# A change to a kernel

A Trainium2 kernel in raw Bass. Each change is traced through the code before it is run; then its result is given, and at the end why.

## The inputs

From the reference program:

~~~python
D_MODEL = 2048
BATCH = 1
SEQ = 256
DEPTH = 2
GRID_W = 64
CTX_LEN = 256
HEAD_DIM = 128
N_Q_HEADS = 8
N_KV_HEADS = 2
Q_PER_KV = N_Q_HEADS // N_KV_HEADS
ATTN_W = N_Q_HEADS * HEAD_DIM
KV_W = N_KV_HEADS * HEAD_DIM
Q_BLOCK = 128
ATTN_SCALE = HEAD_DIM ** -0.5
ROPE_THETA = 10000.0
AXIS_DIM = HEAD_DIM // 2
N_FREQ = AXIS_DIM // 2
CONV_CH = 1024
CONV_WIDTH = 31
CHUNK = 128
SGU_W = D_MODEL
SGU_GROUPS = 8
SGU_GW = SGU_W // SGU_GROUPS
EV_SPLITS = [KV_W, 2 * KV_W, 2 * KV_W + ATTN_W, 2 * KV_W + 2 * ATTN_W,
             2 * KV_W + 2 * ATTN_W + 2 * CONV_CH]
EV_IN = 2 * KV_W + 2 * ATTN_W + 3 * CONV_CH
EV_MIX = ATTN_W + CONV_CH
OD_IN = 3 * SGU_W
N_EVEN = (DEPTH + 1) // 2
N_ODD = DEPTH // 2
EPS = 1e-6
_first_inputs = first_inputs
_narrow_inputs = first_inputs
DEPTH_2 = 1
ATTN_HEADS = 8
ATTN_HEAD_DIM = 128
ATTN_WIDTH = ATTN_HEADS * ATTN_HEAD_DIM
SSM_WIDTH = D_MODEL // 4
SSM_GROUP = 16
SSM_GROUPS = SSM_WIDTH // SSM_GROUP
SSM_STATE = 64
DT_MIN = 1e-3
def setup_inputs(seed=0):
    out = dict(first_inputs(seed))
    for name, value in second_inputs(seed + 1).items():
        if name != "x":
            out[name + "_2"] = value
    return out
def setup_inputs(seed=0):
    import zlib
    import numpy as np
    out = dict(_drawn_inputs(seed))
    spreads = {}
    factors = {'b_ada_2': 8.0,
     'norm1_w_2': 8.0,
     'b_forget_2': 8.0,
     'q_norm_w_2': 8.0,
     'k_norm_w_2': 8.0,
     'ssm_A_re_2': 64.0,
     'ssm_A_im_2': 64.0,
     'ssm_log_dt_2': 64.0,
     'ssm_B_re_2': 64.0,
     'ssm_B_im_2': 64.0,
     'ssm_C_re_2': 64.0,
     'ssm_C_im_2': 64.0,
     'ssm_D_2': 8.0,
     'w_glu_2': 8.0,
     'b_glu_2': 8.0,
     'w_ssm_up_2': 3.148,
     'norm2_w_2': 8.0,
     'w_peer_q_2': 4.836,
     'peer_sub_keys_2': 4.858,
     'peer_u_2': 5.439,
     'peer_v_2': 4.847}
    for name, (base, spread) in spreads.items():
        noise = np.random.default_rng([zlib.crc32(name.encode()), seed]).standard_normal(out[name].shape)
        drawn = base * np.exp(spread * noise) if base else spread * noise
        out[name] = __import__('jax').numpy.asarray(drawn.astype(out[name].dtype))
    for name, factor in factors.items():
        out[name] = (out[name] * factor).astype(out[name].dtype)
    return out
~~~

## The kernel

This version passes the check below. Parts that the changes do not touch are left out, as marked.

~~~python
from contextlib import ExitStack
import concourse.bass as bass
from concourse import mybir
from concourse.alu_op_type import AluOpType as ALU
import numpy as np
F32 = mybir.dt.float32
U32 = mybir.dt.uint32
ACT = mybir.ActivationFunctionType
AX = mybir.AxisListType.X
P = 128
TOK = 256
D = 2048
DT = D // P
EPS = 1e-6
CHUNK = 2048
SLOTS = 4
HEADS = 8
HD = 128
KV = 2
CONV_T = 8
CONV_W = 31
PADW = TOK + CONV_W - 1
SEL = 16
NSLOT = HEADS * SEL
# ... lines 25 to 32 stand in the diff
LATE_FROM = 104
FREED = 32
V_ON_PE = [4 + 5 * i for i in range(8)]
EARLY_DENSE = {8: 0, 12: 1, 16: 2, 20: 3, 24: 4, 28: 5, 25: 6, 29: 7}
PAIRS = P // 2
BSLOTS = 3
FIRST_OUT = NSLOT + 48
DENSE_OUT = 2 * NSLOT - 8
HALF = D // 2
NEG = -1e30
LOWEST = -3.0e38
_hi = float(np.float32(np.floor(2 * np.pi * 2.0 ** 8) / 2.0 ** 8))
_mid = float(np.floor((2 * np.pi - _hi) * 2.0 ** 20) / 2.0 ** 20)
TURN = (_hi, _mid, 2 * np.pi - _hi - _mid)
HALF_TURN = 3.1415925
LN2 = float(np.log(2.0))
LN2_HI = float(np.floor(LN2 * 2.0 ** 14) / 2.0 ** 14)
ROUND = 1.5 * 2.0 ** 23
PIECES = ((0, 4), (4, 4), (8, 4), (12, 3), (15, 1))
FIRST = 14
STREAM = [("first", 16, 1), ("ev", 15, 1), ("kv", 4, 1), ("ez", 9, 1), ("zb", 6, 1), ("ev_out", 16, 1), ("od", 16, 1), ("wv", 16, 1), ("oz", 16, 1), ("od_out", 16, 1), ("w_in", 20, 1), ("v2", 8, 1),
          ("fill0", 1, 1),
          ("glu", 1, 4), ("fill1", 3, 1), ("up0", 1, 4), ("fill2", 1, 1), ("up1", 1, 4), ("fill3", 1, 1), ("up2", 1, 4),
          ("fill4", 1, 1), ("up3", 1, 4), ("fill5", 1, 1), ("attn_up", 8, 2), ("gates", 24, 1), ("w_out", 16, 1), ("peer_q", 16, 1)]
# ... lines 57 to 96 left out
for _n, _w in (("ident", 128), ("ones", 128), ("rot", 128), ("cos", TOK), ("sin", TOK), ("mask", 2 * TOK),
# ... lines 98 to 112 left out
def constants():
# ... lines 114 to 117 left out
    put("ident", np.eye(P))
# ... lines 119 to 129 left out
    put("cos", np.cos(ang))
    put("sin", np.sin(ang))
    qpos = np.arange(2)[None, :, None] * P + np.arange(P)[:, None, None]
    put("mask", np.where(np.arange(TOK)[None, None, :] <= qpos, 0.0, NEG).reshape(P, -1))
    put("halves", np.arange(P)[:, None] // 64 == np.arange(2)[None, :])
    put("iota", np.arange(16.0)[None, :])
    put("iota_keys", np.arange(float(P))[None, :])
    put("head_col", np.arange(33)[None, :] == 1)
    rows = np.arange(P)[:, None]
    put("both_heads", (rows < 2 * HEADS) & (rows % HEADS == np.arange(HEADS)[None, :]))
    put("fold", rows % 32 == np.arange(2 * HEADS)[None, :])
    put("upper", rows < HEADS)
    put("lower", (rows >= HEADS) & (rows < 2 * HEADS))
    put("minus_lower", -1.0 * ((rows >= HEADS) & (rows < 2 * HEADS)))
    return t
def on_pe(n):
    return n in TURN_EARLY or n in TURN_LATE
PE_ROWS = [n for n in range(2 * NSLOT) if on_pe(n)]
def pe_rows_before(n):
    return sum(on_pe(m) for m in range(n))
def dve_rows_before(n):
    return n - pe_rows_before(n)
RING_ROWS = [4 + (NCHUNK + i) % SLOTS for i in range(SLOTS)]
ROW_SLOT, ROW_COUNT, ROW_BEFORE = [], [], []
# ... lines 154 to 160 stand in the diff
def v_on_dve_before(n):
    return n - sum(m < n for m in V_ON_PE)
V_SLOT, V_COUNT, V_BEFORE = [], [], []
for _n in range(2 * NSLOT):
    _last = {_s: max([_m for _m in range(_n) if V_SLOT[_m] == _s], default=-1)
             for _s in range(VSLOTS + (LATE_SLOTS if _n >= LATE_FROM else 0))}
    _slot = min(_last, key=lambda a: _last[a])
    V_BEFORE.append(_last[_slot] if _last[_slot] >= 0 else None)
    V_COUNT.append(V_SLOT.count(_slot) + 1)
    V_SLOT.append(_slot)
def build(nc, xT, ctxT, consts, conds, conds_by_row, vecs, weights, first, ada, keysT, wsT, bs, peer_u, v_rows, v_blocks, out):
    x_kept = nc.dram_tensor("x_kept", (P, 2 * D), F32).ap()
    with ExitStack() as ctx:
        def sb(name, shape, dt=F32):
            return ctx.enter_context(nc.sbuf_tensor(name, shape, dt))
        def sem(name):
            return ctx.enter_context(nc.semaphore(name))
        x = sb("x", [P, DT, TOK])
        x_at = nc.sbuf_base - 4 * DT * TOK
        h = sb("h", [P, DT, TOK])
        proj = sb("proj", [P, 48, TOK])
        ring = sb("ring", [P, SLOTS, CHUNK])
        ring_at = nc.sbuf_base - 4 * SLOTS * CHUNK
        aring = sb("aring", [P, SLOTS, CHUNK])
# ... lines 185 to 188 left out
        vec = sb("vec", [P, D])
# ... lines 190 to 193 left out
        small = sb("small", [P, 192])
        powers = sb("powers", [P, 8, 2, 16])
        seeds = sb("seeds", [P, 2, 16, 16])
        dots = sb("dots", [P, 2, 2, P])
        head_rows = dots[:, :, :, :].rearrange("p a b c -> p a (b c)")
        mix = [nc.alloc_sbuf_tensor_at(f"mix{k}", [P, P // FREED, P, FREED], F32, offset=at) for k, at in enumerate((x_at, ring_at))]
        M = ctx.enter_context(nc.psum_tensor("M", [P, 2048], F32))
        G = [ctx.enter_context(nc.psum_tensor(f"G{i}", [P, 512], F32)) for i in range(2)]
        B6 = ctx.enter_context(nc.psum_tensor("B6", [P, 512], F32))
        B7 = ctx.enter_context(nc.psum_tensor("B7", [P, 512], F32))
        O = [B6, B7]
# ... lines 205 to 207 left out
        def V(name):
            a, w = VEC[name]
            return vec[:, a:a + w]
        def mod(name):
            return mods[:, 16 * MOD[name]:16 * MOD[name] + 16]
        def flat(ap):
            return ap.rearrange("p a b -> p (a b)")
# ... lines 215 to 218 left out
        ident, ones = C("ident"), C("ones")
        def first_bank(e):
            if e < 4:
                return G[e // 2][:, (e % 2) * TOK:(e % 2 + 1) * TOK]
            if e < 12:
                return M[:, (e - 4) * TOK:(e - 3) * TOK]
            return O[(e - 12) // 2][:, (e % 2) * TOK:(e % 2 + 1) * TOK]
# ... lines 226 to 235 left out
        eps = small[:, 8:9]
# ... lines 237 to 246 left out
        gate_weight_sums = [[seeds[:, :, :, :].rearrange("p a b c -> p (a b c)"), dots[:, :, :, :].rearrange("p a b c -> p (a b c)"),
                             cst[:, 384:896], cst[:, 896:1408]],
                            [flat(proj[:, 12 + 2 * k:14 + 2 * k, :]) for k in range(4)]]
        middle_in = {"od": (h, half_sums), "gates": (h, gate_sums), "gates_late": (h, gate_sums),
                     "od_out": (proj[:, 16:32, :], sums_at(0)), "w_out": (proj[:, 0:16, :], sums_at(16))}
        late_squares = flat(proj[:, 32:48, :])
        def weight_sums(name, i):
            if name in ("gates", "gates_late"):
                return gate_weight_sums[i % 2]
            return [sq[:, (i % 2) * D + 512 * k:(i % 2) * D + 512 * (k + 1)] for k in range(4)]
        spare_bank = G[1 - UNIT0["oz"] % 2]
        seven_banks = [M[:, 512 * i:512 * (i + 1)] for i in range(4)] + [B6[:, :], B7[:, :], spare_bank[:, :]]
        middle_banks = {name: seven_banks[0:6] + [G[1 - middle_unit(name) % 2][:, :]] for name in MIDDLE}
        v_tok = [flat(proj[:, 8 * tk:8 * tk + 8, :]) for tk in range(2)]
        v_sums, v_mean, v_std = small[:, 176:184], small[:, 184:186], small[:, 186:188]
        w_re, w_im, tmp4 = proj[:, 36:40, :], proj[:, 40:44, :], proj[:, 44:48, :]
        z_re, z_im = sq[:, 2048:3072], sq[:, 3072:4096]
        scores = [flat(proj[:, 16:24, :]), flat(proj[:, 40:48, :])]
        keys = flat(proj[:, 24:32, :])
        picks = flat(proj[:, 38:39, :]).bitcast(U32)
        gate_w = flat(proj[:, 39:40, :])
        chosen = seeds[:, :, :, :].rearrange("p a b c -> p (a b c)")
        chosen_at = lambda s, tk: chosen[:, s * 256 + tk * P:s * 256 + (tk + 1) * P]
        kept = cst[:, 256:1024]
        kept_idx = lambda s, n: kept[:, (n // P) * 256 + s * P + n % P:(n // P) * 256 + s * P + n % P + 1]
        kept_coef = kept[:, 512:768]
        hot = [vec[:, :].rearrange("p (b s n) -> p b s n", b=2, s=2),
               flat(proj[:, 40:48, :]).rearrange("p (b s n) -> p b s n", b=2, s=2)]
# ... lines 275 to 280 stand in the diff
            late = pe_rows_before(2 * NSLOT) - pe_rows_before(NSLOT + SEL)
            i = pe_rows_before(n) - pe_rows_before(NSLOT + SEL)
            return range(P // 4 * i // late, P // 4 * (i + 1) // late)
        def u_slot(n):
            s = ROW_SLOT[n]
            return vec[:, :] if s == 8 else (aring[:, s, :] if s < 4 else ring[:, s - 4, :])
        turned_row = acc[:, 1, :]
        diag = lambda i: proj[:, 37, (i % 2) * P:(i % 2 + 1) * P]
        h_late = tiles(sq[:, 0:D], DT)
        cond_in = [sem(f"cond_in{i}") for i in range(3)]
        consts_in, vecs_in, ctx_in = sem("consts_in"), sem("vecs_in"), sem("ctx_in")
        x_in = [sem(f"x_in{k}") for k in range(4)]
        shift_done, ctx_scaled = sem("shift_done"), sem("ctx_scaled")
        tables_ready, ssm_c, ssm_taken = sem("tables_ready"), sem("ssm_c"), sem("ssm_taken")
        spatial_in, keys_in = sem("spatial_in"), sem("keys_in")
        w_in = [sem(f"w_in{s}") for s in range(SLOTS)]
        ada_in = [sem(f"ada_in{s}") for s in range(FIRST_SLOTS)]
        unit_done, unit_evac = sem("unit_done"), sem("unit_evac")
        ada_used, scale_done, cond_ready = sem("ada_used"), sem("scale_done"), sem("cond_ready")
        first_scaled, first_done = sem("first_scaled"), sem("first_done")
        dve_step = sem("dve_step")
        sum_in, sum_done, std_ready = sem("sum_in"), sem("sum_done"), sem("std_ready")
        folded, var_in = sem("folded"), sem("var_in")
        group_sums, group_sums_kept = sem("group_sums"), sem("group_sums_kept")
        h_scaled, h_ready, hc_ready = sem("h_scaled"), sem("h_ready"), sem("hc_ready")
        head_sq, head_sums, head_std = sem("head_sq"), sem("head_sums"), sem("head_std")
        head_inv, head_spread, head_used = sem("head_inv"), sem("head_spread"), sem("head_used")
        rot_in, rot_done, qk_ready = sem("rot_in"), sem("rot_done"), sem("qk_ready")
        v_turned, v_ready = sem("v_turned"), sem("v_ready")
        s_done, nmax_ready, exp_done, p_ready = sem("s_done"), sem("nmax_ready"), sem("exp_done"), sem("p_ready")
# ... lines 311 to 329 left out
        picked, dot_done, gelu_done, coef_ready, v_added = (sem("picked"), sem("dot_done"), sem("gelu_done"),
                                                            sem("coef_ready"), sem("v_added"))
        row_turned, row_kept, row_dotted, diag_read = (sem("row_turned"), sem("row_kept"), sem("row_dotted"), sem("diag_read"))
        h_kept = sem("h_kept")
        diag_made, v_summed, first_half_done = sem("diag_made"), sem("v_summed"), sem("first_half_done")
        turned, turned_kept = sem("turned"), sem("turned_kept")
        hot_far, hot_near, hot_weighed = sem("hot_far"), sem("hot_near"), sem("hot_weighed")
        hot_marked = sem("hot_marked")
        spread, mix_in, block_used = sem("spread"), sem("mix_in"), sem("block_used")
# ... lines 339 to 343 left out
        def _(sp):
# ... lines 345 to 375 left out
            for j in range(PAIRS):
# ... lines 377 to 381 left out
                if j == FREED // 2 + BSLOTS:
                    sp.wait_ge(x_stored, 16)
                    sp.dma_start(x_tok, x_kept).then_inc(x_back, 16)
            for i, (part, tk) in enumerate(((0, 0), (1, 0), (1, 1), (0, 1))):
                sp.wait_ge(out_ready, i + 1)
                sp.dma_start(out[tk * P:(tk + 1) * P, part * HALF:(part + 1) * HALF],
                             x_tok[:, tk * D + part * HALF:tk * D + (part + 1) * HALF]).then_inc(stored, 16)
            sp.wait_ge(stored, 64)
        @block.gpsimd
        def _(pool):
# ... lines 392 to 425 left out
            for n in range(2 * NSLOT):
# ... lines 427 to 431 left out
                if before is not None and on_pe(before):
# ... lines 433 to 450 left out
        def _(pe):
            unit_bank = lambda u: G[u % 2]
# ... lines 453 to 535 left out
            def head_rows_spread(n, row=0):
                heads_n[1] += 1
                pe.wait_ge(head_inv, heads_n[1])
                for i in range(2):
                    for c in range(n // 2):
                        at = 32 * c + i
                        mm = nc.tensor.matmul(M[:, 512 * c + i * TOK:512 * c + (i + 1) * TOK],
                                              lhsT=ident[32 * c:32 * c + 32, at:at + 1].to_broadcast([32, P]),
# ... lines 544 to 553 left out
            def attention(base, nk, q_of, k_of, v_of, pt, extra, between={}, copying={}):
# ... lines 555 to 569 left out
                for hh in range(HEADS):
# ... lines 571 to 575 left out
                    for kt in range(nk):
                        for qt in range(2):
                            mm = nc.tensor.transpose(M[:, 1024 + kt * 256 + qt * P:1024 + kt * 256 + (qt + 1) * P],
                                                     att[:, qt * w + kt * P:qt * w + (kt + 1) * P], ident)
# ... lines 580 to 585 left out
                    for kt in range(nk):
                        mm = nc.tensor.matmul(O[hh % 2][:, 0:TOK], lhsT=v_of(hh, kt),
# ... lines 588 to 653 left out
            for g in range(KV):
                for kt in range(4):
                    mm = nc.tensor.transpose(M[:, 1024 + kt * 256 + g * P:1024 + kt * 256 + (g + 1) * P],
                                             kv_vals[:, g, kt * P:(kt + 1) * P], ident)
# ... lines 658 to 666 left out
            def ez_and_mean():
                ez(6)
                pe.wait_ge(unit_evac, UNIT0["ez"] + 7)
                feature_sum(flat(proj[:, 8:16, :]), CONV_T, bank=G[1])
# ... lines 671 to 673 left out
            def zb_and_variance():
                zb(2)
                pe.wait_ge(unit_evac, UNIT0["ez"] + 9)
                feature_sum(flat(proj[:, 16:24, :]), CONV_T, bank=G[1])
# ... lines 678 to 687 left out
            def by_sevens(name, rhs, sums, banks, c, i, k, n_waits):
# ... lines 689 to 694 left out
                for n, (tokens, columns) in enumerate(products):
                    for signal, value in n_waits.get(n, ()):
# ... lines 697 to 703 left out
            def middle_by_sevens(name):
# ... lines 705 to 717 left out
                for f in range(8):
                    for tk in range(2):
                        mm = nc.tensor.transpose(M[:, f * TOK + tk * P:f * TOK + (tk + 1) * P],
                                                 out[2 * tk + f // 4][:, f % 4 * P:(f % 4 + 1) * P], ident)
# ... lines 722 to 774 left out
            for t in range(DT):
                c, at = t % 4, VEC["w_f"][0] + 16 * t
                mm = nc.tensor.matmul(B7[32 * c:32 * c + 32, 0:TOK], lhsT=vec[:, at:at + 32], rhs=h[:, t, :],
# ... lines 778 to 782 left out
            def turn_b():
                pe.wait_ge(ssm_bc, 1)
                for n in range(8):
                    mm = nc.tensor.transpose(M[:, n * P:(n + 1) * P], att[:, n * P:(n + 1) * P], ident)
# ... lines 787 to 831 left out
            values_by_token(0, G)
# ... lines 833 to 867 left out
            for t in range(DT):
                mm = nc.tensor.matmul(M[:, t * P:(t + 1) * P], lhsT=mod("gate3")[:, t:t + 1].to_broadcast([P, P]), rhs=ident,
# ... lines 870 to 872 left out
            def turn_to_tokens(src, n):
                b = n % 4
                half = (b % 2) * 1024
                if n >= 2:
                    pe.wait_ge(ht_copied, n - 1)
                for j in range(8):
                    t, c = (b % 2) * 8 + j, b // 2
                    mm = nc.tensor.transpose(M[:, half + j * P:half + (j + 1) * P], src[:, t, c * P:(c + 1) * P], ident)
                mm.then_inc(ht_done, 1)
            def key_scores(r):
                if r == 0:
                    pe.wait_ge(keys_in, 16)
                pe.wait_ge(unit_evac, UNIT0["peer_q"] + r + 1)
                if r >= 2:
                    pe.wait_ge(sc_copied, r - 1)
                for half in range(2):
                    mm = nc.tensor.matmul(O[r % 2][:, half * P:(half + 1) * P], lhsT=proj[:, r, half * P:(half + 1) * P],
                                          rhs=keys[:, r * P:(r + 1) * P], start=True, stop=True)
                mm.then_inc(sc_done, 1)
            dense("peer_q", [h], count=1, fresh=3)
            pe.wait_ge(g3_ready, 1)
            for r in range(1, 16):
                dense("peer_q", [h], first=r, count=1)
                key_scores(r - 1)
                if r <= 8:
                    turn_to_tokens(h if r <= 4 else x, r - 1)
            key_scores(15)
# ... lines 900 to 913 stand in the diff
                if n >= 2:
                    pe.wait_ge(mix_in, n - 1)
                far, near = hot[tk][:, g % 2, 0, :], hot[tk][:, g % 2, 1, :]
                for k in range(4):
                    mm = nc.tensor.matmul(G[n % 2][:, k * P:(k + 1) * P], lhsT=far[:, k * P:(k + 1) * P],
                                          rhs=near[:, k * P:(k + 1) * P], start=True, stop=True)
                mm.then_inc(spread, 1)
            def turn_and_dot(n):
                k, tk = pe_rows_before(n), n // NSLOT
                pe.wait_ge(u_in[ROW_SLOT[n]], 16 * ROW_COUNT[n])
                for half in range(2):
                    if k > 0:
                        pe.wait_ge(row_kept, 2 * k - 1 + half)
                    for j in range(8 * half, 8 * half + 8):
                        mm = nc.tensor.transpose(M[:, j * P:(j + 1) * P], u_slot(n)[:, j * P:(j + 1) * P], ident)
                    mm.then_inc(row_turned, 1)
                if k >= 2:
                    pe.wait_ge(diag_read, k - 1)
                if n >= NSLOT + SEL:
                    pe.wait_ge(h_kept, 1)
                for j in range(DT):
                    if j % 8 == 0:
                        pe.wait_ge(row_kept, 2 * k + 1 + j // 8)
                    tokens = h_late[:, j, :] if n >= NSLOT + SEL else h[:, j, tk * P:(tk + 1) * P]
                    mm = nc.tensor.matmul(O[k % 2][:, 0:P], lhsT=turned_row[:, j * P:(j + 1) * P], rhs=tokens,
                                          start=(j == 0), stop=(j == DT - 1))
                mm.then_inc(row_dotted, 1)
            def rows_on_pe(first, last):
                for n in range(first, last):
                    if on_pe(n):
                        turn_and_dot(n)
            pe.wait_ge(ht_copied, 8)
            rows_on_pe(0, 7 * SEL)
            turn_picks(0)
            rows_on_pe(7 * SEL, NSLOT + SEL)
            turn_coefs(0)
            for n in range(NSLOT + SEL, 2 * NSLOT):
                if on_pe(n):
# ... lines 952 to 958 stand in the diff
                if half == 0:
                    pe.wait_ge(diag_made, i + 1)
                    pe.wait_ge(v_in[V_SLOT[n]], 16 * V_COUNT[n])
                mm = nc.tensor.matmul(O[half][:, 0:512], lhsT=diag(i), rhs=v_slots[V_SLOT[n]][:, half * 512:(half + 1) * 512],
                                      start=(i == 0), stop=(i == len(V_ON_PE) - 1))
                if half:
                    mm.then_inc(v_summed, 1)
            def dense_rows(j, tk, halves=(0, 1)):
                for half in halves:
                    at = (j % 2) * HALF + half * 512
                    mm = nc.tensor.matmul(M[:, tk * HALF + half * 512:tk * HALF + (half + 1) * 512],
                                          lhsT=mix[tk][:, j // FREED, :, j % FREED], rhs=blocks[j // 2 % BSLOTS][:, at:at + 512],
                                          start=(j == 0), stop=(j == P - 1))
                return mm
            def block_here(i):
                pe.wait_ge(block_in[i % BSLOTS], 16 * (i // BSLOTS + 1))
            pe.wait_ge(diag_read, len(PE_ROWS))
            for g in range(P // 4):
                spread_coefs(1, g)
                if g % 4 >= 2:
                    add_row(g // 4, g % 4 - 2)
                if g in EARLY_DENSE:
                    block_here(EARLY_DENSE[g] // 4)
                    dense_rows(EARLY_DENSE[g] // 2, 0, [EARLY_DENSE[g] % 2])
            pe.wait_ge(mix_in, P // 2)
# ... lines 984 to 1001 left out
        def _(act):
            def leave(u, dst, func, i=0, per=0, scale=1.0, bias=0.0):
                act.wait_ge(unit_done, u + 1 + i)
                nc.scalar.activation(dst, G[u % 2][:, 0:TOK], func, bias=bias, scale=scale).then_inc(unit_evac, 1)
# ... lines 1006 to 1031 left out
            def modulate(nth, shift, after={}):
                for t in range(DT):
# ... lines 1034 to 1043 left out
                    if not nth and t + 1 in COLUMNS_ON_PE:
                        act.wait_ge(group_sums, COLUMNS_ON_PE.index(t + 1) + 1)
                        nc.scalar.activation(column_sums, B7[:, 0:TOK], ACT.Copy).then_inc(group_sums_kept, 1)
# ... lines 1047 to 1053 left out
            def softmax_steps(base, nk, pt, scale, between={}):
                w = nk * P
                def exps(hh):
# ... lines 1057 to 1059 left out
                    for qt in range(2):
                        src = M[:, qt * w:(qt + 1) * w] if nk == 4 else att[:, qt * w:(qt + 1) * w]
                        nc.scalar.activation(att[:, qt * w:(qt + 1) * w], src, ACT.Exp, bias=small[:, 2 + qt:3 + qt],
                                                 scale=scale, accum_out=small[:, 4 + qt:5 + qt]).then_inc(exp_done, 1)
                exps(0)
                for hh in range(HEADS):
# ... lines 1066 to 1068 left out
                    nc.scalar.activation(pt, M[:, 1024:1024 + nk * 256], ACT.Copy).then_inc(pt_copied, 1)
# ... lines 1070 to 1074 left out
            act.dma_start(vec[:, 0:256], vecs[:, 0:256]).then_inc(vecs_in, 16)
# ... lines 1076 to 1083 left out
            nc.scalar.activation(small[:, 10:11], eps, ACT.Sqrt)
# ... lines 1085 to 1087 left out
            modulate(0, mod("shift0"), {
                2: lambda: act.dma_start(vec[:, 256:NVEC], vecs[:, 256:NVEC]).then_inc(vecs_in, 16),
# ... lines 1090 to 1092 left out
            for e in range(FIRST):
# ... lines 1094 to 1097 left out
                if e < 4:
                    dst, func = (kv_keys if e < 2 else kv_vals)[:, e % 2, 0:TOK], ACT.Copy
                else:
                    dst, func = proj[:, 4 + e, :], (ACT.Copy if e < 12 else ACT.Sigmoid)
# ... lines 1102 to 1106 left out
            def modulate_ctx(first):
                for t in range(first, first + 8):
                    nc.scalar.activation(hc[:, t, :], hc[:, t, :], ACT.Identity, bias=mod("shift0c")[:, t:t + 1],
                                         scale=small[:, 176 + t:177 + t]).then_inc(hc_ready, 1)
# ... lines 1111 to 1114 left out
            leave_many(u + 6, 0, 2, ACT.Copy)
            act.wait_ge(ctx_scaled, 1)
            modulate_ctx(0)
            leave_many(u + 8, 2, 1, ACT.Copy)
            modulate_ctx(8)
            leave_many(u + 9, 3, 5, ACT.Copy)
# ... lines 1121 to 1125 left out
            for t in range(4):
                leave(UNIT0["kv"] + t, (kv_keys if t < 2 else kv_vals)[:, t % 2, TOK:2 * TOK], ACT.Copy)
# ... lines 1128 to 1132 left out
            nc.scalar.activation(sq[:, 3072:4096], M[:, 1024:2048], ACT.Copy).then_inc(v_ready, 1)
# ... lines 1134 to 1142 left out
            def zb_and_std():
                zb(2)
                std(CONV_T * P, count=2, bank=G[1])
# ... lines 1146 to 1160 left out
            nc.scalar.activation(small[:, 64:96], small[:, 64:96], ACT.Sin).then_inc(trig_out, 1)
# ... lines 1162 to 1182 left out
            nc.scalar.activation(part_sums, B6[:, 0:TOK], ACT.Copy, scale=1.0 / 32).then_inc(group_sums_kept, 1)
# ... lines 1184 to 1188 left out
            leave_many(u, 0, 4, ACT.Copy)
            act.wait_ge(group_sums, len(COLUMNS_ON_PE) + 2)
            nc.scalar.activation(f_parts, B7[:, 0:TOK], ACT.Copy).then_inc(group_sums_kept, 1)
            def copy_b():
                act.wait_ge(ssm_bt, 1)
                nc.scalar.activation(sq[:, 0:1024], M[:, 0:1024], ACT.Copy).then_inc(ssm_btc, 1)
            def gelu_y(q):
                act.wait_ge(ssm_yd, q + 1)
                nc.scalar.activation(proj[:, q, :], proj[:, q, :], ACT.Gelu).then_inc(ssm_g, 1)
            copy_b()
            leave_many(u + 4, 4, 1, ACT.Copy)
# ... lines 1200 to 1203 left out
            for q in range(1, 4):
                leave_many(u + 5 * q, 5 * q, 5, ACT.Copy)
                gelu_y(q - 1)
            def values_by_token(part, banks):
                act.wait_ge(unit_done, UNIT0["v2"] + 4 * part + 4)
                for tk in range(2):
                    at = 20 + 4 * tk + 2 * part
                    nc.scalar.activation(flat(proj[:, at:at + 2, :]), banks[tk][:, 0:512], ACT.Copy).then_inc(unit_evac, 2)
            values_by_token(0, G)
# ... lines 1213 to 1216 left out
            leave(UNIT0["fill0"], proj[:, 44, :], ACT.Copy)
            for t in range(4):
                leave(UNIT0["glu"] + t, proj[:, 28 + t, :], ACT.Sigmoid, bias=V("b_glu")[:, t:t + 1])
            leave_many(UNIT0["fill1"], 45, 2, ACT.Copy)
            leave(UNIT0["fill1"] + 2, proj[:, 47, :], ACT.Copy)
            def ssm_up(first):
                for n in range(4 * first, 4 * first + 4):
                    leave(UNIT0[f"up{first}"] + n % 4, sq[:, n * TOK:(n + 1) * TOK] if n < 8 else proj[:, 20 + n, :], ACT.Copy)
            softmax_steps(8, 2, sq[:, 2048:2560], 1.0,
                          {0: lambda: ssm_up(0), 1: lambda: leave(UNIT0["fill2"], proj[:, 36, :], ACT.Copy),
                           2: lambda: ssm_up(1), 3: lambda: leave(UNIT0["fill3"], proj[:, 37, :], ACT.Copy),
                           4: lambda: ssm_up(2), 5: lambda: leave(UNIT0["fill4"], proj[:, 38, :], ACT.Copy),
                           6: lambda: ssm_up(3), 7: lambda: leave(UNIT0["fill5"], proj[:, 39, :], ACT.Copy)})
# ... lines 1230 to 1233 left out
            for n in range(8):
                leave(UNIT0["attn_up"] + n, sq[:, (8 + n) * TOK:(9 + n) * TOK], ACT.Copy)
            leave_many(UNIT0["attn_up"] + 8, 20, 4, ACT.Copy)
            leave_many(UNIT0["attn_up"] + 12, 40, 4, ACT.Copy)
# ... lines 1238 to 1245 left out
            act.dma_start(keys, keysT).then_inc(keys_in, 16)
            std(D)
            modulate(3, mod("shift3"))
            def keep_scores(r):
                act.wait_ge(sc_done, r + 1)
                for tk in range(2):
                    ins = nc.scalar.activation(scores[tk][:, r * P:(r + 1) * P], O[r % 2][:, tk * P:(tk + 1) * P], ACT.Copy)
                ins.then_inc(sc_copied, 1)
            def to_tokens(dst, n):
                act.wait_ge(ht_done, n + 1)
                b = n % 4
                half = (b % 2) * 1024
                nc.scalar.activation(dst[:, (b // 2) * D + half:(b // 2) * D + half + 1024], M[:, half:half + 1024],
                                     ACT.Copy).then_inc(ht_copied, 1)
            leave(UNIT0["peer_q"], proj[:, 0, :], ACT.Copy)
            for r in range(1, 16):
                leave(UNIT0["peer_q"] + r, proj[:, r, :], ACT.Copy)
                keep_scores(r - 1)
                if r <= 8:
                    to_tokens(sq if r <= 4 else flat(acc[:, :, :]), r - 1)
            keep_scores(15)
            def gate_exp(tk):
                act.wait_ge(gexp_in, tk + 1)
                g = gate_w[:, tk * P:(tk + 1) * P]
# ... lines 1270 to 1283 stand in the diff
                both = hot[0][:, g % 2, :, :]
                for s in range(2):
                    for k in range(4):
                        ins = nc.scalar.activation(both[:, s, k * P:(k + 1) * P], C("iota_keys"), ACT.Abs,
                                                   bias=kept_idx(s, 4 * g + k), scale=-1.0)
                ins.then_inc(hot_far, 1)
                act.wait_ge(hot_far, g + 1)
                b = both.rearrange("p s n -> p (s n)")
                nc.scalar.activation(b, b, ACT.Relu, bias=ones[:, 0:1], scale=-1.0).then_inc(hot_near, 1)
                act.wait_ge(hot_near, g + 1)
                for k in range(4):
                    ins = nc.scalar.activation(both[:, 0, k * P:(k + 1) * P], both[:, 0, k * P:(k + 1) * P], ACT.Copy,
                                               scale=kept_coef[:, 4 * g + k:4 * g + k + 1])
                ins.then_inc(hot_weighed, 1)
            def keep_mix(tk, g):
                act.wait_ge(spread, tk * (P // 4) + g + 1)
                nc.scalar.activation(mix[tk][:, :, 4 * g:4 * g + 4, :],
                                     G[g % 2][:, :].rearrange("p (t a j) -> p a t j", t=4, a=P // FREED), ACT.Copy).then_inc(mix_in, 1)
            def keep_row(n):
                k = pe_rows_before(n)
                for half in range(2):
                    act.wait_ge(row_turned, 2 * k + half + 1)
                    if half == 0 and k > 0:
                        act.wait_ge(row_dotted, k)
                    nc.scalar.activation(turned_row[:, half * 1024:(half + 1) * 1024], M[:, half * 1024:(half + 1) * 1024],
                                         ACT.Copy).then_inc(row_kept, 1)
            def rows_on_pe(first, last):
                for n in range(first, last):
                    if on_pe(n):
                        keep_row(n)
            act.wait_ge(x_stored, 16)
            rows_on_pe(0, 6 * SEL)
            gate_exp(0)
            rows_on_pe(6 * SEL, 7 * SEL)
            keep_picks(0)
            rows_on_pe(7 * SEL, NSLOT)
            dots_gelu(0)
            nc.scalar.activation(h_late, h[:, :, P:2 * P], ACT.Copy).then_inc(h_kept, 1)
            rows_on_pe(NSLOT, NSLOT + SEL)
            keep_coefs(0)
            act.wait_ge(turned_kept, 2)
            for n in range(NSLOT + SEL, 2 * NSLOT):
                if on_pe(n):
                    keep_row(n)
                    for g in spreads_after(n):
# ... lines 1329 to 1339 stand in the diff
                far = hot[1][:, g % 2, 0, :]
                for k in range(4):
                    n = P + 4 * g + k
                    ins = nc.scalar.activation(far[:, k * P:(k + 1) * P], far[:, k * P:(k + 1) * P], ACT.Copy,
                                               scale=kept_coef[:, n:n + 1])
                ins.then_inc(hot_weighed, 1)
            def make_diag(i):
                n = V_ON_PE[i]
                if i >= 2:
                    act.wait_ge(v_summed, i - 1)
                nc.scalar.activation(diag(i), ident, ACT.Copy, scale=dots[:, 1, n // NSLOT, n % NSLOT:n % NSLOT + 1]).then_inc(diag_made, 1)
            act.wait_ge(turned_kept, 4)
            weigh_hot(0)
            for g in range(P // 4):
                if g % 4 == 0:
                    make_diag(g // 4)
                if g + 1 < P // 4:
                    weigh_hot(g + 1)
                keep_mix(1, g)
        @block.vector
        def _(dve):
            V_ = nc.vector
            counts = {}
            def step(ins, on=None):
                s, key = (dve_step, "step") if on is None else (on, on.name)
                counts[key] = counts.get(key, 0) + 1
                ins.then_inc(s, 1)
                dve.wait_ge(s, counts[key])
# ... lines 1368 to 1407 left out
            def head_inverse(n, row=0):
                counts["head"] = counts.get("head", 0) + 1
                dve.wait_ge(head_std, counts["head"])
                step(V_.reciprocal(head_rows[0:16 * n, row, :], head_rows[0:16 * n, row, :]), on=head_inv)
            def head_scale(src, n, weight):
                counts["spread"] = counts.get("spread", 0) + 1
# ... lines 1414 to 1422 left out
            def softmax(base, nk, scale, finish, between={}, waiting={}):
                w = nk * P
                probs = att[:, 0:2 * w].rearrange("p (a b) -> p a b", a=2)
                def maxima(hh):
# ... lines 1427 to 1433 left out
                    step(V_.tensor_reduce(small[:, 0:2], s, AX, ALU.max))
                    step(V_.tensor_scalar(small[:, 2:4], small[:, 0:2], -scale, None, ALU.mult), on=nmax_ready)
                maxima(0)
                for hh in range(HEADS):
                    dve.wait_ge(exp_done, 2 * (base + hh + 1))
                    step(V_.reciprocal(small[:, 6:8], small[:, 4:6]))
                    step(V_.tensor_scalar(probs[:, 0, :], probs[:, 0, :], small[:, 6:7], None, ALU.mult))
                    step(V_.tensor_scalar(probs[:, 1, :], probs[:, 1, :], small[:, 7:8], None, ALU.mult), on=p_ready)
# ... lines 1442 to 1446 left out
                    finish(hh, O[hh % 2][:, 0:TOK])
# ... lines 1448 to 1450 left out
            S = lambda a: small[:, a:a + 16]
# ... lines 1452 to 1496 left out
            def later_tables():
# ... lines 1498 to 1535 left out
                step(V_.tensor_scalar(small[:, 9:10], V("q_norm_2"), HD ** -0.5, None, ALU.mult))
# ... lines 1537 to 1654 left out
            def conv_centre():
                centre(conv, CONV_T, 3, bank=G[1])
# ... lines 1657 to 1672 left out
            def add_residual(name, k, added=None, kept=sq):
                t, n = PIECES[k]
                dve.wait_ge(unit_evac, UNIT0[name] + t + n)
                xs, squares = flat(x[:, t:t + n, :]), kept[:, t * TOK:(t + n) * TOK]
# ... lines 1677 to 1833 left out
            for i in range(2, 8):
                sum_weights("od_out", i)
                if i == 2:
                    add_residual("od_out", 0, added=att, kept=late_squares)
# ... lines 1838 to 1841 left out
            add_residual("od_out", 1, added=att, kept=late_squares)
            add_residual("od_out", 2, added=att, kept=late_squares)
            ada_part(6, 12, 4)
            add_residual("od_out", 3, added=att, kept=late_squares)
            add_residual("od_out", 4, added=att, kept=late_squares)
# ... lines 1847 to 1903 left out
            step(head_scale(queries, 8, small[:, 9:10]), on=qk_ready)
# ... lines 1905 to 1956 left out
            for i in range(8):
                sum_weights("w_out", i)
                if i == 3:
                    add_residual("w_out", 0, kept=late_squares)
# ... lines 1961 to 1967 left out
            for k in range(1, len(PIECES)):
                add_residual("w_out", k, kept=late_squares)
# ... lines 1970 to 1979 left out
            sif = small[:, 16:48].rearrange("p (s k) -> p s k", s=2)
            half_i, half_f = small[:, 48:80].bitcast(U32), small[:, 80:112]
            gsum, number = small[:, 112:128], small[:, 128:144]
# ... lines 1983 to 1996 left out
            def name_experts(tk, hh):
                here = slice(hh * SEL, (hh + 1) * SEL)
                pair3 = scores[tk][:, 2 * hh * P:(2 * hh + 2) * P].rearrange("p (a b) -> p a b", a=16)
                step(V_.tensor_copy(small[:, 16:48], si[tk][:, 2 * hh * SEL:(2 * hh + 2) * SEL]))
# ... lines 2001 to 2003 left out
                for s in range(2):
# ... lines 2005 to 2007 left out
                    step(V_.tensor_reduce(chosen_at(s, tk)[:, here], pair3, AX, ALU.add))
                step(V_.scalar_tensor_tensor(out=number, in0=chosen_at(0, tk)[:, here], scalar=128.0,
                                             in1=chosen_at(1, tk)[:, here], op0=ALU.mult, op1=ALU.add))
# ... lines 2011 to 2037 left out
            def dot(n):
                dve.wait_ge(u_in[ROW_SLOT[n]], 16 * ROW_COUNT[n])
                tk, s = n // NSLOT, n % NSLOT
                V_.tensor_tensor_reduce(out=u_slot(n), in0=sq[:, tk * D:(tk + 1) * D], in1=u_slot(n), scale=1.0, scalar=0.0,
                                        op0=ALU.mult, op1=ALU.add, accum_out=dots[:, 0, tk, s:s + 1]).then_inc(dot_done, 1)
            def read_diagonal(n):
# ... lines 2044 to 2048 left out
                V_.tensor_tensor_reduce(out=att[:, D:D + P], in0=O[k % 2][:, 0:P], in1=ident, scale=1.0, scalar=0.0,
                                        op0=ALU.mult, op1=ALU.add, accum_out=dots[:, 0, tk, s:s + 1]).then_inc(diag_read, 1)
            def coefficients(tk):
                dve.wait_ge(gelu_done, tk + 1)
                step(tt(dots[:, 1, tk, :], dots[:, 0, tk, :], gate_w[:, tk * P:(tk + 1) * P], ALU.mult), on=coef_ready)
            def v_add(n):
                tk = n // NSLOT
                y = total[:, tk * HALF:(tk + 1) * HALF]
                c = dots[:, 1, tk, n % NSLOT:n % NSLOT + 1]
# ... lines 2058 to 2064 left out
            def one_hots(g):
                if g >= 2:
                    dve.wait_ge(spread, P // 4 + g - 1)
                both = hot[1][:, g % 2, :, :].rearrange("p s (k n) -> p s k n", k=4)
                where = kept[:, 256:512].rearrange("p (s n) -> p s n", s=2)[:, :, 4 * g:4 * g + 4]
                keys_of_all = C("iota_keys").unsqueeze(1).unsqueeze(1).to_broadcast([P, 2, 4, P])
                V_.tensor_tensor(both, keys_of_all, where.unsqueeze(3).to_broadcast([P, 2, 4, P]),
                                 ALU.is_equal).then_inc(hot_marked, 1)
            for part in range(4):
                pick_part(part)
            dve.wait_ge(ht_copied, 4)
            parts, shares = 4, {}
            for n in range(2 * NSLOT):
                if not on_pe(n):
                    dot(n)
                for m in PE_ROWS:
                    if READ_BEHIND[m] == n:
                        read_diagonal(m)
                if parts < 8 * HEADS and (n % 2 == 1 if n < SEL else n % 4 == 0):
                    pick_part(parts)
                    parts += 1
                    if parts % (4 * HEADS) == 0:
                        shares[n + 12] = parts // (4 * HEADS) - 1
                if n in shares:
# ... lines 2089 to 2100 stand in the diff
                y, x_half = total[:, tk * HALF:(tk + 1) * HALF], x_tok[:, tk * D:tk * D + HALF]
                step(tt(y, y, att[:, 0:HALF], ALU.mult))
                step(tt(x_half, x_half, y, ALU.add), on=out_ready)
            def finish_dense(tk):
                y, x_half = total[:, 0:HALF], x_tok[:, tk * D + HALF:(tk + 1) * D]
                step(tt(y, M[:, tk * HALF:(tk + 1) * HALF], att[:, HALF:D], ALU.mult))
                step(tt(x_half, x_half, y, ALU.add), on=out_ready)
            def add_sums_of_rows():
                dve.wait_ge(v_summed, len(V_ON_PE))
                dve.wait_ge(v_added, v_on_dve_before(NSLOT))
                for half in range(2):
                    y = total[:, half * 512:(half + 1) * 512]
                    step(tt(y, y, O[half][:, 0:512], ALU.add))
            for n in range(P // 4 + len(V_ON_PE), 2 * NSLOT):
                if n == NSLOT + 8:
                    add_sums_of_rows()
                if n == FIRST_OUT:
                    dve.wait_ge(x_back, 16)
                    finish_gathered(0)
                if n == DENSE_OUT:
                    dve.wait_ge(first_half_done, 1)
                    finish_dense(0)
                if n == DENSE_OUT + 6:
                    dve.wait_ge(block_used, PAIRS)
# ... lines 2125 to 2162 left out
        if any(w is m for m in (u_, od_out_, w_out_)):
# ... lines 2164 to 2216 left out
~~~

## The check

Each version is built for the chip and then run in the instruction-level simulator with its race detector on. The run must end, and the outputs must be finite and agree with the reference within bounds. A version can fail by a data race, a semaphore race, a deadlock, NaN or inf, wrong values, a read of memory that it has not written, or a refusal by the build. The simulator fills memory that was never written with NaN and refuses most reads of bytes that still belong to an earlier tile. The race detector takes semaphore waits and drains, with what follows from them, as order. Queue order serves between TensorE's matmuls and transposes, except in the row-tile case below; on another engine it does not order a compute instruction's write after an earlier compute instruction's read, whatever the distance. It also counts as data races, when nothing orders them, two engines on one PSUM bank and 32-partition quadrant, reads included; two matmuls from different row tiles of one tiling mode into one bank and quadrant; and two Pool instructions in which different Q7 cores both read or both write the same 16 partitions, the cores being counted from each operand's start partition. A wait on an engine's compute instruction covers its earlier compute instructions. Most reads of SBUF or PSUM bytes last written under another tensor's name are refused, padding included.

## Change 1, to the kernel above

~~~diff
--- before.py
+++ after.py
@@ -25,8 +25,11 @@
 EARLY = 24
 TURN_EARLY = range(26, 144, 4)
 TURN_LATE = range(144, 246, 5)
-FREE_BEHIND = 4
+FREE_BEHIND = {n: 4 if n in TURN_EARLY else 6 for n in [*TURN_EARLY, *TURN_LATE]}
+LAST_ON_PE = max(TURN_LATE)
+PICKS_TURNED = LAST_ON_PE - 5
 READ_BEHIND = {n: n + (6 if n in TURN_EARLY else 8) for n in [*TURN_EARLY, *TURN_LATE]}
+READ_BEHIND[LAST_ON_PE] = 255
 EXP_AT = 222
 VSLOTS = 5
 LATE_SLOTS = 4
@@ -154,7 +157,7 @@
 for _n in range(2 * NSLOT):
     _free = [0, 1, 2, 3, 8] if _n < EARLY else ([0, 1, 2, 3] + RING_ROWS + [8] if _n < NSLOT else range(8))
     _last = {_s: max([_m for _m in range(_n) if ROW_SLOT[_m] == _s], default=-1) for _s in _free}
-    _slot = min(_free, key=lambda a: _last[a] + (FREE_BEHIND if on_pe(_last[a]) else 0))
+    _slot = min(_free, key=lambda a: _last[a] + FREE_BEHIND.get(_last[a], 0))
     ROW_BEFORE.append(_last[_slot] if _last[_slot] >= 0 else None)
     ROW_COUNT.append(ROW_SLOT.count(_slot) + 1)
     ROW_SLOT.append(_slot)
@@ -275,6 +278,8 @@
         blocks = [sq[:, 0:D], sq[:, D:2 * D], flat(proj[:, 40:48, :])]
         v_slots = [acc[:, 0, 0:HALF], acc[:, 0, HALF:D], acc[:, 1, 0:HALF], acc[:, 1, HALF:D], flat(proj[:, 32:36, :])]
         v_slots += [flat(mix[1][:, 0, FREED * k:FREED * (k + 1), :]) for k in range(LATE_SLOTS)]
+        turned_picks = [G[0][:, 0:2 * P], O[0][:, 2 * P:4 * P]]
+        turned_coefs = [G[1][:, 0:P], O[1][:, 2 * P:3 * P]]
         total = vec
         x_tok = flat(x[:, :, :])
         def spreads_after(n):
@@ -900,14 +905,12 @@
             pe.wait_ge(sc_copied, 16)
             def turn_picks(tk):
                 pe.wait_ge(picked, HEADS * (tk + 1))
-                if tk == 1:
-                    pe.wait_ge(mix_in, P // 4)
                 for s in range(2):
-                    mm = nc.tensor.transpose(G[0][:, s * P:(s + 1) * P], chosen_at(s, tk), ident)
+                    mm = nc.tensor.transpose(turned_picks[tk][:, s * P:(s + 1) * P], chosen_at(s, tk), ident)
                 mm.then_inc(turned, 1)
             def turn_coefs(tk):
                 pe.wait_ge(coef_ready, tk + 1)
-                nc.tensor.transpose(G[1][:, 0:P], dots[:, 1, tk, :], ident).then_inc(turned, 1)
+                nc.tensor.transpose(turned_coefs[tk], dots[:, 1, tk, :], ident).then_inc(turned, 1)
             def spread_coefs(tk, g):
                 pe.wait_ge(hot_weighed, tk * (P // 4) + g + 1)
                 n = tk * (P // 4) + g
@@ -952,7 +955,8 @@
                     turn_and_dot(n)
                     for g in spreads_after(n):
                         spread_coefs(0, g)
-            turn_picks(1)
+                if n == PICKS_TURNED:
+                    turn_picks(1)
             turn_coefs(1)
             def add_row(i, half):
                 n = V_ON_PE[i]
@@ -1270,14 +1274,14 @@
                 nc.scalar.activation(g, g, ACT.Exp).then_inc(gexp_out, 1)
             def keep_picks(tk):
                 act.wait_ge(turned, 2 * tk + 1)
-                nc.scalar.activation(kept[:, tk * 256:(tk + 1) * 256], G[0][:, 0:256], ACT.Copy).then_inc(turned_kept, 1)
+                nc.scalar.activation(kept[:, tk * 256:(tk + 1) * 256], turned_picks[tk], ACT.Copy).then_inc(turned_kept, 1)
             def dots_gelu(tk):
                 act.wait_ge(dot_done, dve_rows_before(NSLOT * (tk + 1)))
                 act.wait_ge(diag_read, pe_rows_before(NSLOT * (tk + 1)))
                 nc.scalar.activation(dots[:, 0, tk, :], dots[:, 0, tk, :], ACT.Gelu).then_inc(gelu_done, 1)
             def keep_coefs(tk):
                 act.wait_ge(turned, 2 * tk + 2)
-                nc.scalar.activation(kept_coef[:, tk * P:(tk + 1) * P], G[1][:, 0:P], ACT.Copy).then_inc(turned_kept, 1)
+                nc.scalar.activation(kept_coef[:, tk * P:(tk + 1) * P], turned_coefs[tk], ACT.Copy).then_inc(turned_kept, 1)
             def one_hots(g):
                 if g >= 2:
                     act.wait_ge(spread, g - 1)
@@ -1329,11 +1333,13 @@
                         one_hots(g)
                         if g > 0:
                             keep_mix(0, g - 1)
+                if n == PICKS_TURNED:
+                    keep_picks(1)
                 if n == EXP_AT:
                     gate_exp(1)
+                    nc.scalar.activation(small[:, 1:2], small[:, 0:1], ACT.Gelu)
+            dots_gelu(1)
             keep_mix(0, P // 4 - 1)
-            keep_picks(1)
-            dots_gelu(1)
             keep_coefs(1)
             def weigh_hot(g):
                 act.wait_ge(hot_marked, g + 1)
@@ -2089,12 +2095,14 @@
                     share_picks(shares[n])
                 if n == NSLOT + SEL - 1:
                     coefficients(0)
+            dve.wait_ge(turned_kept, 3)
+            one_hots(0)
+            one_hots(1)
             coefficients(1)
-            dve.wait_ge(turned_kept, 4)
-            dve.wait_ge(mix_in, P // 4)
             in_burst = [n for n in range(P // 4 + len(V_ON_PE)) if n not in V_ON_PE]
             for g in range(P // 4):
-                one_hots(g)
+                if g >= 2:
+                    one_hots(g)
                 v_add(in_burst[g])
             def finish_gathered(tk):
                 dve.wait_ge(v_added, v_on_dve_before(NSLOT * (tk + 1)))
~~~

### Trace

1. The diff, hunk by hunk.
 - Constants: `FREE_BEHIND` becomes a dict (4 or 6), `LAST_ON_PE` and `PICKS_TURNED` are new, `READ_BEHIND[LAST_ON_PE] = 255`.
 - Slot choice uses `FREE_BEHIND.get`, so `ROW_SLOT`, `ROW_COUNT` and `ROW_BEFORE` may alter.
 - `turned_picks` is G[0] columns 0:256 and O[0] columns 256:512; `turned_coefs` is G[1] columns 0:128 and O[1] columns 256:384.
 - PE `turn_picks` loses its `mix_in` wait; both transposes use the new places.
 - PE calls `turn_picks(1)` inside the row loop.
 - ACT copies from the new places.
 - ACT calls `keep_picks(1)` in the loop, adds a one-element Gelu, and puts `dots_gelu(1)` before the last `keep_mix(0, 31)`.
 - DVE waits `turned_kept` 3, makes two one-hots before `coefficients(1)`, and drops the waits on `turned_kept` 4 and `mix_in` 32.

2. The numbers. `TURN_EARLY` is 26, 30, ..., 142: 30 rows. `TURN_LATE` is 144, 149, ..., 244: 21 rows. Total 51. `LAST_ON_PE` = 244 and `PICKS_TURNED` = 239, which is on PE (144 + 95). Ordinals: row 229 is k=47, 234 is k=48, 239 is k=49, 244 is k=50. Dots go to `O[k % 2]`: row 234 to O[0], 239 to O[1], 244 to O[0].

3. Slot table. `_last` can be -1; the old `on_pe(-1)` was false and `.get(-1, 0)` gives 0, so nothing breaks. Release waits and counts are derived from the same tables, and a changed choice still names the last user in `ROW_BEFORE`. Late rows use slots 0 to 7, whose `u_slot` is aring or ring. The table closes.

4. Does reading row 244 at position 255 stall anything? Its only PE waiter is `pe.wait_ge(diag_read, len(PE_ROWS))` after the loop, besides ACT's `dots_gelu(1)` wait for 51. DVE reaches row 255 without needing either. Row 239 is read at 247, so the order of k is kept. No cycle.

5. `turned_coefs[1]` in O[1]. PE waits `coef_ready` 2. DVE gives that after `gelu_done` 2, which ACT gives after `diag_read` 51. Every diagonal read is therefore over. ACT's `keep_coefs(1)` reads O[1]; the next PE writer is `add_row`, behind `spread_coefs(1, g)`, which waits `hot_weighed` 33 or more, given by ACT after `keep_coefs(1)`. Ordered both ways.

6. The lost `mix_in` wait on DVE. `v_add` writes `total`, which is `vec`, and `hot[0]` is also `vec`. For rows under 128 the written half is columns 0:1024. `hot[0]` with b=0 is those columns (even g), b=1 is 1024:2048. Could `v_add` of row 0 meet PE reading for g=30? ACT does `one_hots(31)`, then `keep_mix(0, 30)`, which waits `spread` 31, before `dots_gelu(1)`; DVE waits `gelu_done` 2 in `coefficients(1)`. So the g=30 read is over. The g=31 read is of the other half. The first-burst rows stay below 128, so this suspicion closes.

7. Early DVE one-hots. `hot[1]` is proj[40:48], formerly `scores[1]`. `parts` goes from 4 to 12 by n=15, then one per fourth row from n=16; 64 is reached at n = 16 + 4*51 = 220, and the share is at 232. DVE's own picking is done, and `turned_kept` 3 covers the new `kept[:, 256:512]`. From g=2 the `spread` wait remains. ACT's `weigh_hot(0)` follows `hot_marked` 1 and `turned_kept` 4. Ordered.

8. `turn_picks(1)` in the loop, PE order: `turn_and_dot(239)`; spreads for i=19, which are g = 32*19//21 = 28 and g = 32*20//21 - 1 = 29; then `picked >= 16`; then two transposes into O[0] columns 256:512. Who else touches the bank of O[0] (B6)? DVE's `read_diagonal(234)` reads `O[0][:, 0:P]`, and `READ_BEHIND[234]` = 242, so DVE reads it after the dot of row 242.

9. Is that read ordered before the transposes? In `turn_and_dot(239)`, `pe.wait_ge(diag_read, k - 1)` is for 48, which means k = 0 to 47, up to row 229 read at position 237. Row 234 would need 49. `row_kept` and `hot_weighed` come from ACT, whose row and spread steps wait `row_turned`, `row_dotted` and `spread`, all from PE. `picked` comes from the choosing, whose last part is at position 220 with its share at 232, both before 242; the line of the increment is left out, but its work is placed there. `u_in` for row 239 rests on a slot's previous user, an earlier row. None reaches 242.

10. Could the order run the other way, the read waiting for the transposes? The diagonal needs row 234's `row_dotted`, signalled before the transposes; the DVE wait on `turned_kept` 3 stands only after the whole row loop. So neither side waits for the other.

11. Do the disjoint columns (0:128 against 256:512) save it? The Trainium skill's PSUM page states that two engines on one bank and 32-partition quadrant collide whatever the columns, reads included. All 128 partitions are used by both. ACT's `keep_picks(1)` waits only `turned` 3, so its read of O[0] is likewise unordered with DVE's read of row 234.

12. Row 244 on PE afterwards: it waits `diag_read` 49 and, before matmuls into O[0], `row_kept` 101, which ACT gives after `keep_picks(1)`. That side is closed; only row 234's read is exposed. The added Gelu writes small column 1, with no later printed reader. Transposes of 128 by 128 fp32 into PSUM are legal and fit the bank.

13. Weighing. Nothing found leads to a hang or refusal, and the values would likely be right in simulation. The certain fault is PE writing and ACT reading B6 with DVE's read of row 234 in no order with either; the race detector should report a PSUM bank conflict.

Verdict before the run: it fails with a data race (chance of passing: 10 in 100).

### Result

The version failed with a data race.

~~~text
PsumBankConflict: PSUM bank conflict (core 0): PE WRITE(B6) and the earlier DVE READ(B6) both use PSUM bank 6, partitions 0-31, and nothing orders them: the earlier instruction is DVE instruction #2514 and engine PE is only synchronized with DVE instructions through #2505.
Prior Instruction I-17643 : DVE TENSOR_TENSOR_REDUCE wait:S[diag_read]>=48 out=[dt.float32@att_set+2048:[[2288, 128], [1, 128]], dt.float32@dots_set+234:[[512, 128], [1, 1]]] in=[dt.float32@B6_set:[[512, 128], [1, 128]], dt.float32@cst_set:[[1614, 128], [1, 128]], 0, 1] isa_opcode=174 verify=True op_name=TENSOR_TENSOR_REDUCE rd1_en=True subdim=0 shape=CustomDveShape.TTSS imm2=0.0 row=1 perf_max=0 stateful=False 
Current Instruction I-9469 :  PE Matmult wait:S[picked]>=16 out=[dt.float32@B6_set+256:[[512, 128], [1, 128]]] in=[dt.float32@cst_set:[[1614, 128], [1, 128]], dt.float32@seeds_set+128:[[512, 128], [1, 128]]] start_tensor_calc=True stop_tensor_calc=True is_transpose=True tile_size=(128, 128) tile_position=(0, 0) 
~~~

## Trying a fix

Step 9 found it. The `PE WRITE(B6)` at column 256 behind `picked` 16 is `turn_picks(1)`; DVE #2514, reading `dots` column 234, is row 234's diagonal. PE is synchronized only through #2505. The transposes need `diag_read` 49, which also covers ACT's `keep_picks(1)`.

~~~diff
--- before.py
+++ after.py
@@ -906,4 +906,6 @@
             def turn_picks(tk):
                 pe.wait_ge(picked, HEADS * (tk + 1))
+                if tk == 1:
+                    pe.wait_ge(diag_read, pe_rows_before(PICKS_TURNED))
                 for s in range(2):
                     mm = nc.tensor.transpose(turned_picks[tk][:, s * P:(s + 1) * P], chosen_at(s, tk), ident)
~~~

`pe_rows_before(239)` is 49, so both transposes follow row 234's read, and ACT's copy follows through `turned` 3. Row 244's matmuls already wait for that copy. DVE reaches the read at position 242 with row 234's dot signalled, so no cycle shows. `turned_coefs[1]` is behind all diagonal reads. The residual risk is an ordering hidden by this first fault, in the slot choice, the early one-hots or the moved Gelu, where some lines are left out. Chance of passing: 85 in 100.

The patched version passed the check.

The pass confirms that the wait for 49, `pe_rows_before(PICKS_TURNED)`, orders the transposes and ACT's copy after row 234's diagonal read; the patched version was not run on a chip. It cures the fault and keeps the change. It asks early for the wait that row 244 makes anyway. The try's "reading `dots` column 234" is false: #2514 lists `dt.float32@dots_set+234` among its outputs, and reads B6.

## Why change 1 failed

The deciding rule is the checker's, also on the Trainium skill's PSUM page: two engines conflict within one bank and quadrant whatever the columns, reads included. Before the change the picks went to G[0] behind `mix_in` 32, a bank that no diagonal read touches, so row 234 needed no wait. By that page a chip would be harmed when the accesses overlap: it raises `PSUM_COLLISION`, and colliding reads mostly return wrong data.

The trace in hindsight. The forecast was right. Steps 8 and 9 decided it, with step 11 giving the bank rule.

Step 9 is incomplete: ACT's `gate_exp(1)` at 222 also waits `gexp_in`, whose increment is not printed, nor is the increment of `picked`. The message settles both, since what PE knows of DVE ends before the read. Step 11's second conflict, ACT's `keep_picks(1)` on B6, was not reported; in the patched version that copy still reads B6 and passes, because `turned` 3 now comes after row 234's read. The first run stopped before it could test the closures in steps 5 to 7 for `turned_coefs`, `vec` and `hot[1]`. The patched version keeps all three as the change made them, and passed.

To carry over. When an access is moved into spare columns of a PSUM bank, list the other engines' reads and writes of that bank in the same quadrants, whatever their columns, and check that each is ordered before or after it. For those that must come before, compare the last semaphore value waited for with the ordinal of the latest.
